# Transformer block with gated linear attention, dilated attention and squared-ReLU MLP

A Trainium2 kernel in Tile, and a series of changes to it. Each change is traced through the code, then its result is given.

The kernel normalises 2048 rows, projects them, runs gated linear attention and a three-branch dilated attention, and then applies the output projection, a squared-ReLU MLP and a final norm. Most of the large products use seven or more block products per group, with operands split into high and low parts for `mm3`, accumulated in the PSUM tags `a`, `c`, `d` and `o`. Almost all SBUF data lives in 25 slots of tag `"u"`, while intermediate rows, weight sums and activations pass through DRAM tiles such as `wtD`, `hTD` and `actD`. Between the output projection and the MLP, a queue `norms` holds two `norm_row` calls and one `norm_sums` call per pair of row tiles, and `next_norm` runs one entry per call. Tracked reads and writes of each tile place the semaphores; the order of first writes in the code decides who gets a slot.

## The inputs

The reference program's inputs, by name, type and shape:

~~~text
x: float32 [1, 2048, 1024]
attn_norm_g: float32 [1, 1024]
w_in: float32 [1, 1024, 3088]
gla_gate_w2: float32 [1, 16, 256]
gla_gate_b: float32 [1, 256]
gla_norm_g: float32 [1, 512]
rel_bias: float32 [32, 8]
w_out: float32 [1, 1024, 1024]
mlp_norm_g: float32 [1, 1024]
w_ff1: float32 [1, 1024, 4096]
w_ff2: float32 [1, 4096, 1024]
final_norm_g: float32 [1024]
~~~

## The kernel

This version passes the check below. Parts that the changes do not touch are left out, as marked.

~~~python
import math
from contextlib import ExitStack
import numpy as np
import concourse.bass as bass
import concourse.tile as tile
from concourse import mybir
from concourse.masks import make_identity
F32 = mybir.dt.float32
FR = mybir.dt.float32r
I32 = mybir.dt.int32
AF = mybir.ActivationFunctionType
OP = mybir.AluOpType
AX = mybir.AxisListType
S = 2048
D = 1024
NT = S // 128
HT = NT // 2
CH = D // 128
FF = 4096
EPS = 1e-6
BIG = 3e38
NEG = 1e30
GQ, GK, GV, GR, DQ, DK, DV = 0, 256, 512, 1024, 1552, 2064, 2576
DIL = (1, 4, 16)
SLOT = 2112
AHEAD, LAG = 3, 2
OTHER = [7, 9, 10, 11, 12, 13] + [14 * k + n for k in (1, 2, 3) for n in (0, 8, 10, 11, 12, 13)]
G0, GE = 8, 56
BANKS = {"a": 2, "c": 3, "d": 2, "o": 1}
SUMS = """14 = a00 + a02
9 = a00 - a20
16 = a12 + 14
20 = a02 + a12
t0 = a10 + 16
13 = a31 - a30
25 = a11 + a31
# ... lines 37 to 57 left out
SUMS = [line.split() for line in SUMS.splitlines()]
EARLY, LATE = 5, 12
SINGLE = {0: "a10", 1: "a13", 2: "a32", 22: "a01"}
PRODUCTS = """1 . =00 +01 | +11
# ... lines 62 to 91 left out
PRODUCTS = [_product(line) for line in PRODUCTS.splitlines()]
NPH = len(PRODUCTS)
RESIDUAL = {(0, 1): 5, (3, 0): 6, (0, 0): 7, (1, 0): 8, (3, 1): 9, (2, 1): 10, (1, 1): 11, (2, 0): 14}
MADE = [int(w[0]) for w in SUMS if w[0][0] != "t"]
AT = {p: i for i, p in enumerate(MADE + list(SINGLE))}
def emit(tc, a, stop=99):
    nc = tc.nc
    V, A, G, T, SP = nc.vector, nc.scalar, nc.gpsimd, nc.tensor, nc.sync
    es = ExitStack()
    const = es.enter_context(tc.tile_pool(name="const", bufs=1))
    up = es.enter_context(tc.tile_pool(name="up", bufs=1))
    psum = es.enter_context(tc.tile_pool(name="psum", bufs=1, space=bass.MemoryType.PSUM))
    dram = es.enter_context(tc.tile_pool(name="dram", bufs=1, space=bass.MemoryType.DRAM))
    def ps(tag):
        return psum.tile([128, 512], F32, name="ps_" + tag, tag=tag, bufs=BANKS[tag])
    def slot(name, dt=F32, n=SLOT):
        return up.tile([128, SLOT], dt, name=name, tag="u", bufs=25)[:, :n]
    def view(t, shape):
        n = int(np.prod(shape))
        names = "abcd"[:len(shape)]
        return t[:, :n].rearrange(f"p ({' '.join(names)}) -> p {' '.join(names)}", **dict(zip(names, shape)))
    def bcast_row(ap, n):
        return bass.AP(tensor=ap.tensor, offset=ap.offset, ap=[[0, 128], [1, n]])
    def mm3(out, sh, sl, mh, ml, first, last, **kw):
# ... lines 116 to 122 left out
    ident = const.tile([128, 128], F32, name="ident")
    make_identity(nc, ident)
    perm = const.tile([128, 128], F32, name="perm")
# ... lines 126 to 128 left out
    pair = const.tile([128, 2], F32, name="pair")
# ... lines 130 to 132 left out
    stats = const.tile([128, 48], F32, name="stats")
    gn = stats[:, 44:]
    stat_at = [0]
    def stat(n=1):
        if stat_at[0] + n > 44:
            stat_at[0] = 0
        s = stats[:, stat_at[0]:stat_at[0] + n]
        stat_at[0] += n
        return s
    def rstd_of(ssq, width, n=1, bias=eps):
        r = stat(n)
        A.activation(r, ssq, AF.Ln, bias=bias, scale=1.0 / width)
        A.activation(r, r, AF.Exp, scale=-0.5)
        return r
    def normed(src, dst, g):
        ss = stat()
        A.activation(dst, src, AF.Square, accum_out=ss)
        r = rstd_of(ss, D)
        V.scalar_tensor_tensor(dst, src, r, g, op0=OP.mult, op1=OP.mult)
    def split_transposed(src, dst, tags="cd"):
        for q in range(2):
            pv = view(ps(tags[q]), (4, 128))
# ... lines 155 to 159 left out
    def T_slots(name, n):
        return [[[view(slot(f"{name}{b}{q}{i}", FR), (4, 512)) for i in range(2)] for q in range(2)] for b in range(n)]
    def T_of(m, t):
        return lambda q: [m[t // 4][q][i][:, :, t % 4 * 128:t % 4 * 128 + 128] for i in range(2)]
    def T_at(m, c, b, cols=slice(0, 512)):
        return [m[b][c // 4][i][:, c % 4, cols] for i in range(2)]
    def log_sigmoid(e, p):
        A.activation(e, p, AF.Abs)
        A.activation(e, e, AF.Exp, scale=-1.0)
        A.activation(e, e, AF.Ln, bias=1.0)
        V.scalar_tensor_tensor(e, p, 0.0, e, op0=OP.min, op1=OP.subtract)
    gqD = dram.tile([2, 128, S], F32, name="gqD")
    gkD = dram.tile([2, 128, S], F32, name="gkD")
    gvD = dram.tile([S, 512], F32, name="gvD")
    srD = dram.tile([S, 512], F32, name="srD")
    glD = dram.tile([S, 256], F32, name="glD")
    qD = [dram.tile([128, 2, S], F32, name=f"qD{p}") for p in range(4)]
    kD = [dram.tile([128, 2, S], F32, name=f"kD{p}") for p in range(4)]
    vD = dram.tile([S, 512], F32, name="vD")
    vN = dram.tile([S, 512], F32, name="vN")
    boD = [[dram.tile([S, 132], F32, name=f"boD{p}_{b}") for b in range(2)] for p in range(4)]
    mixD = dram.tile([S, D], F32, name="mixD")
    hD = dram.tile([S, D], F32, name="hD")
    hTD = dram.tile([2, 7, 4, 128, 512], F32, name="hTD")
    actD = dram.tile([NPH, 128, 8, 2, 256], F32, name="actD")
    rowD = dram.tile([8, 3, 384], F32, name="rowD")
    rbD = [dram.tile([8, 128, 384], F32, name=f"rbD{d}") for d in range(3)]
    x2 = a["x"].rearrange("o s d -> (o s) d")
    misc = slot("misc", FR)
    gB = misc[:, :D].bitcast(F32)
    w2b, w2raw = misc[:, D + 512:D + 768], misc[:50, D + 768:D + 1024]
    gTs = [misc[:, D + 768 + 128 * i:D + 896 + 128 * i] for i in range(2)]
    small = const.tile([128, 96], F32, name="small")
    lows = [misc[:, 2 * D:2 * D + 50], small[:, :50].bitcast(FR)]
    GP = 1056
# ... lines 195 to 203 left out
    NG = len(groups)
    scales = {"dq": -0.125, "gq": 0.125}
    order, linked = (1, 2, 5, 6, 3, 7, 4), (1, 2, 6, 5, 7, 3, 4)
    chained = lambda g: groups[g % NG][2] == 128
    jobs = [(g, j) for g in range(2 * NG) for j in (linked if chained(g) else order)]
# ... lines 209 to 215 left out
    TF = {j: [slot(f"tb{j}", FR) for _ in range(2 if j < 7 else 1)] for j in order}
    xt = slot("xt")
    TF[7].append(slot("wcomb", FR))
    TB = {j: [view(t, (4, 512)) for t in TF[j]] for j in order}
    xs = [t[:, D * q:D * q + D] for t in (xp, bp) for q in range(2)] + [c22[:, :D], last[:, :D]]
    xs += [xt[:, D * q:D * q + D] for q in range(2)]
    gD, wD = dram.tile([1, D], F32, name="gD"), dram.tile([17, 256], F32, name="wD")
    nTD = dram.tile([7, 4, 128, 512], F32, name="nTD")
# ... lines 224 to 268 left out
    FREE = {}
# ... lines 270 to 346 left out
    def block(n, k, t):
# ... lines 348 to 351 left out
        B = TB[((1, 2), (4, 3))[t // 4][k]]
        W = view(first_w[n][k], (2, 4, 256))
# ... lines 354 to 361 left out
    def product(at, i):
# ... lines 363 to 370 left out
        B, W = TB[j], comb(at, w)
# ... lines 372 to 435 left out
    def bias_rows():
        rb, oh, rbo = xp[:33, :8], view(xp[:33, 8:], (3, 384)), view(bp[:8], (3, 384))
        SP.dma_start(rb[:32], a["rel_bias"])
        SP.dma_start(oh, a["c_onehot"])
        V.memset(rb[32:33], NEG)
        yield
        V.tensor_scalar(rb[:32], rb[:32], -1.0, None, op0=OP.mult)
        for d in range(3):
            p = ps("d")
            T.matmul(p[:8, :384], rb, oh[:, d], start=True, stop=True)
            V.tensor_copy(rbo[:, d], p[:8, :384])
        SP.dma_start(rowD, rbo)
        yield
    def spread_bias(d, h):
        row = rowD[h:, d]
        tc.keep_in_program_order(
            SP.dma_start(rbD[d][h:h + 2].rearrange("h p n -> p h n"),
                         bass.AP(tensor=row.tensor, offset=row.offset, ap=[[0, 128], [3 * 384, 2], [1, 384]])))
    def split(hi, lo, src):
        A.activation(hi, src, AF.Copy)
        V.tensor_tensor(lo, src, hi.bitcast(F32), op=OP.subtract)
    def x_load(t, dst):
        SP.dma_start(dst, x2[t * 128:t * 128 + 128])
    X = {}
    def x_stat(t):
# ... lines 461 to 464 left out
        G.tensor_tensor(X[t], r, mhalf, op=OP.pow)
    def x_scale(t, cs=slice(0, D)):
        V.scalar_tensor_tensor(xs[t][:, cs], xs[t][:, cs], X[t], CX[:, cs], op0=OP.mult, op1=OP.mult)
    def transposed(xt, last=None, pin=False, by=ident):
        out = []
        for q in range(2):
# ... lines 471 to 478 left out
    def parts(j, i):
        return [v[:, :, i * 128:i * 128 + 128] for v in TB[j]]
# ... lines 481 to 500 left out
    def last_sums(i):
        b11, t2 = view(xs[i], (4, 128)), view(xs[i + 4][:, 512:], (4, 128))
        V.tensor_tensor(b11, t2, b11, op=OP.subtract)
    def squares(dst, src):
        V.transpose(dst.rearrange("p (g c t) -> p g c t", g=4, t=32), src.rearrange("p (c g t) -> p g c t", g=4, t=32))
    def both_halves(v):
        return [v.rearrange("p (g k n) -> p k g n", g=4, k=2)[:, k] for k in range(2)]
    def load_turned(dst, src, n):
        for g in range(4):
            at = bass.AP(tensor=src.tensor, offset=src.offset + 128 * g + n * 8 * 32 * 512,
                         ap=[[512, 32], [32 * 512, 8], [1, 128]])
            (SP, G)[g % 2].dma_start(view(dst[32 * g:32 * g + 32], (8, 128)), at)
    def split_turned(parts_, src, n, pin=False):
        hi, lo = [v[:, :2048].rearrange("p (c b t) -> p b c t", c=4, t=32)[:, 8 * n:8 * n + 8] for v in parts_]
        r = view(src, (8, 4, 32))
        ins = A.activation(hi, r, AF.Copy)
        if pin:
            tc.keep_in_program_order(ins)
        V.tensor_tensor(lo, r, hi.bitcast(F32), op=OP.subtract)
    def second_half():
        for i in range(4):
            for k in range(2):
                SP.dma_start(xp[:, D * k:D * k + D], token_rows(x2, 8 + 4 * k + i, D))
            yield
            for k in range(2):
                xt = xp[:, D * k:D * k + D]
                ss = stat()
                tc.keep_in_program_order(A.activation(bp[:, :D], xt, AF.Square, accum_out=ss))
                r = rstd_of(ss, D)
                V.scalar_tensor_tensor(xt, xt, r, gB, op0=OP.mult, op1=OP.mult)
            yield
            for k in range(2):
                squares(bp[:, D * k:D * k + D], xp[:, D * k:D * k + D])
                yield
            (b11, b21), (b12, b22) = both_halves(bp[:, :D]), both_halves(bp[:, D:2 * D])
            t2, t4, t3 = [view(xp[:, 512 * q:], (4, 128)) for q in range(3)]
            V.tensor_tensor(b12, b12, b11, op=OP.subtract)
            V.tensor_tensor(t2, b22, b12, op=OP.subtract)
            for j, v in ((2, b21), (1, b11), (5, b12), (6, t2), (3, b22), (4, t4), (7, t3)):
                if j == 5:
                    yield
                    V.tensor_tensor(t4, b21, t2, op=OP.subtract)
                    V.tensor_tensor(t3, t2, b11, op=OP.subtract)
                SP.dma_start(view(nTD[j - 1, i], (4, 128)), v)
            yield
# ... lines 546 to 596 left out
        def turned(t):
            return transposed(xs[t], by=perm)
# ... lines 599 to 694 left out
    for q in range(2):
        A.activation(w2b[:, 128 * q:128 * q + 128], ident, AF.Copy, scale=0.0)
    A.activation(w2b[:50], w2raw.bitcast(F32), AF.Copy)
    V.tensor_tensor(w2raw, w2raw.bitcast(F32), w2b[:50].bitcast(F32), op=OP.subtract)
    SP.dma_start(w2b[33:50].bitcast(F32), w2raw[33:].bitcast(F32))
    for gT in gTs:
        A.activation(gT, ident, AF.Copy, scale=0.0)
    wo = a["w_out"].rearrange("o (c p) n -> p (o c) n", p=128)
    wsD = {j: dram.tile([2, 128, 2, 2, 512], F32, name=f"wsD{j}") for j in (1, 12)}
    def split_wo():
        raw, pieces = view(slot("wsum"), (2, D)), view(slot("wsplit", FR), (2, 2, 512))
        for c in range(2):
            G.dma_start(raw[:, c], wo[:, c])
        yield
        for n in range(8):
            c, h = divmod(n, 2)
            p = pieces[:, h]
            r = raw[:, c % 2, 512 * h:512 * h + 512]
            w = gn[:, c:c + 1] if c < 4 else 1.0
            tc.keep_in_program_order(A.activation(p[:, 0], r, AF.Copy, scale=w))
            V.scalar_tensor_tensor(p[:, 1], r, w, p[:, 0].bitcast(F32), op0=OP.mult, op1=OP.subtract)
            G.dma_start(wsD[((1, 12), (2, 3))[c // 4][h]][c % 4 // 2, :, c % 2], p.bitcast(F32))
            if h and c < 2:
                G.dma_start(raw[:, c % 2], wo[:, c + 2])
            yield
    of_wo = split_wo()
    other, back, bias = second_half(), [], bias_rows()
    for at in range(7, len(jobs)):
        g = jobs[at][0]
        prep(at + 2)
        if at in (7 * NG - 7, 7 * NG - 6):
            back.extend(reload(2 * (at - 7 * NG + 7) + k) for k in range(2))
        for i in range(4 if groups[g % NG][2] > 128 else 1):
            ready = gated[:]
            product(at, i)()
            for t in ready:
                gate_product(t)
                gated.remove(t)
        if behind and chained(g):
            f, *args = behind.pop(0)
            f(*args)
        if back and at >= 7 * NG - 5:
            back.pop(0)()
            back.pop(0)()
        if at in OTHER:
            next(other)
        if at == 7 * NG + 25:
            next(of_wo)
        if (g - NG, jobs[at][1]) in ((4, 6), (5, 6), (6, 6), (6, 7)):
            for _ in range(2):
                next(of_wo)
        if at == len(jobs) - 14:
            heads = load_head(0)
        if at in (len(jobs) - 13, len(jobs) - 10, len(jobs) - 9):
            next(heads)
        if at in (7 * NG + 3, 7 * NG + 5):
            next(bias)
        if 7 * NG + 7 <= at < 7 * NG + 19:
            spread_bias(2 - (at - 7 * NG - 7) // 4, (at - 7 * NG - 7) % 4 * 2)
# ... lines 754 to 818 left out
    class Unit:
# ... lines 820 to 822 left out
        def scores(self):
# ... lines 824 to 826 left out
            O = self.b.O
# ... lines 828 to 852 left out
        def transpose(self):
            pb = ps("d")
            for i, (src, _, _, _, _) in enumerate(self.blocks):
                T.transpose(pb[:, i * 128:i * 128 + 128], src, ident)
                if i < len(self.blocks) - 1:
                    yield
            w = 128 * len(self.blocks)
            self.pt = work("pt")
            turn[0] ^= 1
            if turn[0]:
                A.activation(self.pt[:, :w], pb[:, :w], AF.Copy)
            else:
                V.tensor_copy(self.pt[:, :w], pb[:, :w])
            yield
# ... lines 867 to 877 left out
    class Branch:
        pass
    def store_branch(pr, br, O, half=1):
        dst = boD[pr][br - 1]
        if br == 1:
# ... lines 883 to 887 left out
    def combine_load(pr, half):
        ts, u = slice(8 * half, 8 * half + 8), slot("cmb")
        R = [view(u[:, 1056 * b:], (8, 132)) for b in range(2)]
# ... lines 891 to 893 left out
    def combine(pr, t0, n, loaded, X):
        ts = slice(t0, t0 + n)
        R = [outs[pr, 0][:, ts], *[r[:, t0 % 8:t0 % 8 + n] for r in loaded]]
        at = (small if t0 < 8 else gst["small"])[:, t0 // 4 % 2 * 48 if n == 4 else 0:]
        E, Z, M = view(at, (3, n, 2)), view(at[:, 6 * n:], (2, n, 2)), view(at[:, 10 * n:], (n, 2))
        nm = [r[:, :, 130:132] for r in R]
        den = [r[:, :, 0:130:129] for r in R]
        W = X if pr == 3 else G
# ... lines 902 to 930 left out
    due, clock = [], [0]
    def issue_later(n, *args):
        due.append((clock[0] + n, args))
    def issue(now):
# ... lines 935 to 994 left out
    def gla_steps():
        gla_decay(0)
        yield
        gla_load(1)
        gla_scores(0)
        yield
        for t in range(NT):
            more = t + 1 < NT
            sg, sr = gst["sg"], gst["sr"][t % 2]
            A.activation(sg, sr, AF.Abs)
            A.activation(sg, sg, AF.Exp, scale=-1.0)
            if more:
                gla_decay(t + 1)
                yield
            st, at, eq, em = gst["SS"], gst["AT"], gst["eq"][t % 2], gst["em"][t % 2]
            gv, sr, o, ss = gst["gv"][t % 2], gst["sr"][t % 2], gst["o"][t % 2], gst["ss"][t % 2]
            po = view(ps("o"), (2, 256))
            for j in range(2):
                for s in range(2):
                    h, oh = 2 * j + s, po[:, j, s * 128:s * 128 + 128]
                    T.matmul(oh, eq[:, j, s], st[:, j], start=True, stop=False)
                    T.matmul(oh, at[:, h], gv[:, h * 128:h * 128 + 128], start=False, stop=True)
            A.activation(o.rearrange("p (j s) e -> p j (s e)", s=2), po, AF.Copy)
            for h in range(4):
                A.activation(gst["sq"], o[:, h], AF.Square, accum_out=ss[:, h:h + 1])
            A.activation(sg, sg, AF.Ln, bias=1.0)
            V.scalar_tensor_tensor(sg, sr, 0.0, sg, op0=OP.min, op1=OP.subtract)
            yield
            if more:
                kn = gst["kn"]
                pk = view(ps("o"), (2, 128))
                for j in range(2):
                    T.transpose(pk[:, j], em[:, j], ident)
                A.activation(kn, pk, AF.Copy)
                gla_load(t + 2)
                gla_load_v(t + 1)
                yield
                gla_scores(t + 1)
            lr = stat(4)
            A.activation(lr, ss, AF.Ln, bias=eps, scale=1.0 / 128)
            A.activation(lr, lr, AF.Copy, scale=-0.5)
            G.tensor_tensor(o, o, view(sr, (4, 128)), op=OP.mult)
            for h in range(4):
                A.activation(sg[:, h * 128:h * 128 + 128], sg[:, h * 128:h * 128 + 128], AF.Exp, bias=lr[:, h:h + 1])
            yield
            V.tensor_tensor(o, o, view(sg, (4, 128)), op=OP.mult)
            issue_later(4, token_rows(mixD, t, D, width=512), o.rearrange("p h e -> p (h e)"))
            if more:
                pi, w = view(ps("o"), (2, 256)), gst["w"][1 - t % 2]
                for j in range(2):
                    T.matmul(pi[:, j], kn[:, j], gv[:, j * 256:j * 256 + 256], start=True, stop=True)
                for s in range(2):
                    r = slice(64 * s, 64 * s + 64)
                    V.tensor_tensor(st[r], st[r], pi[r, :, s * 128:s * 128 + 128], op=OP.add)
                for j in range(2):
                    A.activation(st[:, j], st[:, j], AF.Copy, scale=w[:, j:j + 1])
                yield
    WO, WB = {}, {}
    def block_view(j, c):
        if (j, c // 2) not in WB:
            WB[j, c // 2] = view(slot(f"wb{j}", FR), (2, 2, 512))
        return [WB[j, c // 2][:, c % 2, i] for i in range(2)]
# ... lines 1057 to 1063 left out
        return block_view(j, c)
    def load_wo(c):
        if isinstance(c, tuple):
            load_parts(*c)
        else:
            raw = slot("woraw")[:, :D]
            SP.dma_start(raw, wo[:, c])
            w = WO[c - 4] = view(slot("wo", FR), (2, D))
            split(w[:, 0], w[:, 1], raw)
    wtD = dram.tile([4, 128, 2 * D], F32, name="wtD")
    def sum_wo(c):
        raw = slot("wtsum")
        for k in range(2):
            SP.dma_start(raw[:, D * k:D * k + D], wo[:, c + 4 * k])
        yield
        A.activation(raw[:, :D], raw[:, :D], AF.Copy, scale=gn[:, c:c + 1])
        yield
        b11, b12, b21, b22 = [raw[:, 512 * k:512 * k + 512] for k in range(4)]
        for n, (dst, x, y) in enumerate(((b12, b12, b11), (b22, b22, b12), (b21, b21, b22), (b11, b22, b11))):
            G.tensor_tensor(dst, x, y, op=OP.subtract)
            if n < 3:
                yield
        issue_later(4, wtD[c], raw[:, :2 * D])
        yield
    def mix_wo(c):
        raw = slot("wtraw")
        for k in range(2):
            (G if c else SP).dma_start(raw[:, D * k:D * k + D], wtD[c, :, D * k:D * k + D])
        for k, j in ((1, 5), (3, 6), (2, 4), (0, 7)):
            split(*block_view(j, c), raw[:, 512 * k:512 * k + 512])
    list(heads)
    for part in range(4):
        pack_q(0, 2, part)
    ring["pes"], ring["pts"] = view(slot("pe"), (4, 512)), view(slot("pt"), (4, 512))
    vs = {}
    for d in (2, 1, 0):
        load_bias(d)
# ... lines 1101 to 1103 left out
    def alternate(*streams):
        streams = list(streams)
        while streams:
            for x in list(streams):
                if next(x, streams) is streams:
                    streams.remove(x)
    def before(b):
        pr, hh = divmod(b.h, 2)
        if (pr, b.br) not in outs:
            outs[pr, b.br] = view(slot(f"O{b.br}"), (NT, 132))
        b.head, b.O = pairs[b.h], outs[pr, b.br]
# ... lines 1115 to 1121 left out
    plan = {}
    def at_unit(n, *f):
        plan.setdefault(n, []).append(f)
    got, running = {}, {}
    def combine_at(pr, t0, n, at, steps):
        if at is not None:
            at_unit(at + AHEAD, lambda: got.update({(pr, t0 // 8): combine_load(pr, t0 // 8)}))
        def step():
            if (pr, t0) not in running:
                running[pr, t0] = combine(pr, t0, n, got[pr, t0 // 8], V if pr == 3 and t0 % 8 else G)
            next(running[pr, t0], None)
        for k in steps:
            at_unit(k + AHEAD, step)
    for pr in range(4):
# ... lines 1136 to 1138 left out
        for hh, br in seq:
            b = Branch()
            b.h, b.br = 2 * pr + hh, br
            m = 4 if br == 2 else 2
            first = len(units)
            if br:
                for part in range(4) if first else ():
                    at_unit(first - 4 + part, pack_q, b.h, br, part)
            if br == 2 and first:
                pieces = load_head(b.h)
                for n in (13, 11, 8):
                    at_unit(first - n, lambda p: next(p), pieces)
                if hh == 0:
                    for half in range(2):
                        combine_at(pr - 1, 8 * half, 8, first - 2 + 7 * half, [first + 4 + 7 * half + n for n in range(8)])
            if (pr, br) != (3, 0):
                for n in range(0, NT, m):
                    units.append(Unit(b, range(n, n + m)))
            elif hh:
                for n in range(0, NT, 4):
                    for w in (was, b):
                        units.extend(Unit(w, range(n + k, n + k + 2)) for k in (0, 2))
                for n, at in ((0, 8), (4, 15), (8, 14), (12, 18)):
                    combine_at(3, n, 4, first + 5 + n // 8 if n % 8 == 0 else None, [first + at + k for k in range(4)])
            was = b
    NU = len(units)
    sums_wo = [x for c in range(4) for x in [sum_wo(c)] * 6]
    for n, x in enumerate(sums_wo):
        at_unit(8 + AHEAD + 2 * n, next, x)
    for i in range(8):
        at_unit(NU - 28 + 3 * i + AHEAD, load_wo, (4, (1, 0), (12, 0), 5, (1, 1), (12, 1), 6, 7)[i])
    gla = gla_steps()
    for k in range(-AHEAD, NU + LAG):
        tr, pv, sc = iter(()), iter(()), iter(())
        if 0 <= k < NU:
            tr = units[k].transpose()
        if 0 <= k - LAG:
            u = units[k - LAG]
            u.b.v = vs[u.b.h // 2, u.b.br]
            pv = u.values()
        if k + AHEAD < NU:
            u = units[k + AHEAD]
            if u.ns[0] == 0:
                before(u.b)
            sc = u.scores()
        issue(k)
        for f, *args in plan.get(k + AHEAD, ()):
            f(*args)
        alternate(pv, sc, tr)
        if k >= G0 and (k - G0) * GE // 100 > (k - G0 - 1) * GE // 100:
            next(gla, None)
        if 0 <= k - LAG:
            u = units[k - LAG]
            if u.ns[-1] == NT - 1:
                after(u.b)
            elif u.ns[-1] == HT - 1 and u.b.h % 2 and u.b.br == 1:
                store_branch(u.b.h // 2, 1, u.b.O, 0)
    for _ in gla:
        pass
    for k in range(NU + LAG + AHEAD, max(plan) + 1):
        for f, *args in plan.get(k, ()):
            f(*args)
    issue(NU + 99)
    if stop <= 2:
        es.close()
        return
    gs, bb = slot("gs"), slot("bb")
    gM, scr = gs[:, :D], gs[:, D:2 * D]
    hb4 = [v for k in range(2) for v in both_halves(bb[:, D * k:D * k + D])]
    rb, TF, TB = [], {}, {}
    norms = []
    def store_T(t, *which):
        half, i = t // HT, t % 4
        for j, q in which:
            SP.dma_start(view(hTD[half, j - 1, i], (4, 128)), hb4[q] if isinstance(q, int) else q)
    def norm_row(h, t):
        ss = stat()
        A.activation(scr, h, AF.Square, accum_out=ss)
        r = rstd_of(ss, D)
        V.scalar_tensor_tensor(scr, h, r, gM, op0=OP.mult, op1=OP.mult)
        k = t % HT // 4
        squares(bb[:, D * k:D * k + D], scr)
        store_T(t, *(((1, 0), (2, 1)) if k == 0 else ((3, 3),)))
    def norm_sums(t, x):
        b11, b21, b12, b22 = hb4
        t2, t4, t3 = [view(v, (4, 128)) for v in (x[:, 0, :512], x[:, 0, 512:], x[:, 1, :512])]
        V.tensor_tensor(b12, b12, b11, op=OP.subtract)
        V.tensor_tensor(t2, b22, b12, op=OP.subtract)
        V.tensor_tensor(t4, b21, t2, op=OP.subtract)
        V.tensor_tensor(t3, t2, b11, op=OP.subtract)
        store_T(t, (5, b12), (6, t2), (4, t4), (7, t3))
    turns = [0]
    def token_pieces(half, first, pace):
        parts_at = {}
        for n in range(14):
            parts_at.setdefault(first + n * pace // 100, []).append(n)
        piece = lambda n: rb[n // 2 % 2][:, 1024 * (n % 2):1024 * (n % 2) + 1024]
        def load(n):
            if n < 14:
                load_turned(piece(n), hTD[half, order[n // 2] - 1], n % 2)
        def step(at):
            if at == first - 4:
                while len(rb) < 2:
                    rb.append(slot("rb"))
                for n in range(4):
                    load(n)
            for n in parts_at.get(at, ()):
                j = order[n // 2]
                if j not in TF:
                    TF[j] = [slot(f"hb{j}", FR) for _ in range(2)]
                    TB[j] = [view(v, (4, 512)) for v in TF[j]]
                split_turned(TF[j], piece(n), n % 2)
                load(n + 4)
        return step
    tiles = [8 * half + i + 4 * k for half in range(2) for i in range(4) for k in range(2)]
    mxs, xhs = {}, {}
    def load_mix(p):
        if p < 8:
            u = mxs[p] = view(slot("mx"), (2, D))
            for e in range(2):
                t = tiles[2 * p + e]
                to = D - 128 if t < 8 else D
                for cs in (slice(0, 512), slice(512, to)) if p == 0 else (slice(0, to),):
                    SP.dma_start(u[:, e, cs], mixD[t * 128:t * 128 + 128, cs])
    def load_x(p, pin=False):
        if p < 8:
            u = xhs[p] = view(slot("xh"), (2, D))
            for e in range(2):
                t = tiles[2 * p + e]
                ins = SP.dma_start(u[:, e], x2[t * 128:t * 128 + 128])
                if pin:
                    tc.keep_in_program_order(ins)
    def mix_block(p, e, q, tag):
        t = tiles[2 * p + e]
        pv = view(ps(tag), (4, 128))
        for k in range(4):
            of = mxs[p][:, e, (4 * q + k) * 128:(4 * q + k + 1) * 128]
            T.transpose(pv[:, k], outs[3, 0][:, t, 1:129] if t < 8 and 4 * q + k == 7 else of, ident)
        return pv
    w1 = a["w_ff1"].rearrange("o (c p) n -> p (o c) n", p=128)
    NP = FF // 256
    order = (1, 2, 6, 5, 7, 3, 4)
    apart = [(g, j) for g in range(2) for j in order]
    mixed = [(0, 1), (0, 2), (0, 6), (1, 1), (0, 5), (1, 2), (0, 7), (1, 6), (0, 3), (1, 5), (0, 4), (1, 7), (1, 3), (1, 4)]
    jobs1 = [(g + n, j) for g in range(0, 2 * NP, 2) for n, j in (mixed if g in (0, NP - 2, NP) else apart)]
    raw1, acc1 = [], []
    def load_w1(g, halves=(0, 1)):
        if g < 2 * NP:
            if len(raw1) < 2:
                raw1.append(view(slot("w1raw"), (CH, 256)))
            g0 = g % NP * 256
            for k in halves:
                G.dma_start(raw1[g % 2][:, 4 * k:4 * k + 4], w1[:, 4 * k:4 * k + 4, g0:g0 + 256])
    def prep1(at):
        if at >= len(jobs1):
            return
        g, j = jobs1[at]
        r = raw1[g % 2]
        (a11, a12), (a21, a22) = [[r[:, 4 * k:4 * k + 4, n * 128:n * 128 + 128] for k in range(2)] for n in range(2)]
        c = combs0[at % 4]
        split(c[:, 0], c[:, 1], {1: a11, 2: a12, 6: a11, 5: a21, 7: a11, 3: a12, 4: a22}[j])
        if j == 2:
            V.tensor_tensor(a21, a21, a22, op=OP.add)
            V.tensor_tensor(a11, a21, a11, op=OP.subtract)
            V.tensor_tensor(a12, a12, a11, op=OP.subtract)
        if j == 6:
            V.tensor_tensor(a11, a22, a11, op=OP.subtract)
        if j in (7, 4):
            load_w1(g + 2, (0,) if j == 7 else (1,))
    tags = list("acdcadco")
    def bank():
        tags.append(tags.pop(0))
        return ps(tags[-1])
    xs1, ring1, even, odd, sums1, banks = [], [], [], [], [], {}
    def act_block(name, cs):
        i, k = int(name[1]), int(name[2])
        t, lo = divmod(i, 2)
        return cs[k % 2][:, 2 * (k // 2) + t, 256 * lo:256 * lo + 256]
    def act_sums(half, q, cs, which):
        if not ring1:
            ring1.extend([view(slot("ring1"), (8, 256)), view(xs1[0][:, 1024:], (4, 256))])
        outs_, temps = ring1
        for name, _, x, op, y in which:
            at = MADE.index(int(name)) if name[0] != "t" else None
            value = lambda v: (act_block(v, cs) if v[0] == "a" else temps[:, int(v[1])] if v[0] == "t"
                               else outs_[:, MADE.index(int(v)) % 8])
            dst = temps[:, int(name[1])] if at is None else outs_[:, at % 8]
            V.tensor_tensor(dst, value(x), value(y), op=OP.add if op == "+" else OP.subtract)
# ... lines 1327 to 1329 left out
    def product1(at):
        g, j = jobs1[at]
        half, gh = divmod(g, NP)
        q, par = divmod(gh, 2)
        if not xs1:
            xs1.append(slot("xs1"))
        cs = even if par == 0 else odd
        if len(cs) < (2, 1)[par]:
            cs.append(view(slot("acc1"), (4, 512)))
        C4 = cs[q % len(cs)]
        X = xs1[0][:, 512 * par:512 * par + 512]
        c11, c12, c21, c22 = [C4[:, n] for n in range(4)]
        both = (even[q % len(even)], C4)
        if j in (1, 2, 5):
            banks[par, j] = bank()
        p = banks[par, {6: 1, 7: 1, 4: 1, 3: 5}.get(j, j)]
        B, W = TB[j], combs0[at % 4]
        for c in range(4):
            mm3(p, W[:, 0, c], W[:, 1, c], B[0][:, c], B[1][:, c], c == 0 and j in (1, 2, 5), c == 3,
                skip_group_check=True)
        def square(v):
            A.activation(v, v, AF.Relu)
            A.activation(v, v, AF.Square)
        def single(n):
            for r, name in SINGLE.items():
                if int(name[2]) % 2 == par and 2 * (int(name[2]) // 2) + int(name[1]) // 2 == n:
                    SP.dma_start(actD[AT[r], :, q, half], act_block(name, both))
        if j in (1, 6, 5):
            A.activation(c22 if j == 5 else X, p, AF.Copy)
        elif j == 2:
            V.tensor_tensor(c11, p, X, op=OP.add)
            square(c11)
            single(0)
        elif j == 7:
            V.tensor_tensor(c22, p, c22, op=OP.add)
            square(c22)
            single(3)
        elif j == 3:
            V.tensor_tensor(c12, p, X, op=OP.add)
            square(c12)
            single(1)
            if par:
                sums1.append(act_sums(half, q, both, SUMS[EARLY:LATE]))
        else:
            A.activation(c21, p, AF.Relu)
            A.activation(c21, c21, AF.Square)
            single(2)
            sums1.append(act_sums(half, q, both, SUMS[LATE:] if par else SUMS[:EARLY]))
    def some_sums(n=3):
        for _ in range(n):
            while sums1 and next(sums1[0], 0) == 0:
                sums1.pop(0)
    order = (1, 2, 6, 5, 7, 3, 4)
    combs0, raw0, held0 = [], [], {}
    def raw_block(p, e, q):
        if p < 8:
            if not raw0:
                raw0.append(view(slot("ar"), (4, 4, 128)))
            A.activation(raw0[0][:, 2 * e + q], mix_block(p, e, q, "c"), AF.Copy)
    def prep0(g):
        if g >= 56:
            return
        if not combs0:
            combs0.extend(view(c[:, 1024 * q:], (2, 4, 128)) for c in [slot("mcomb", FR) for _ in range(2)]
                          for q in range(2))
        a11, a12, a21, a22 = [raw0[0][:, n] for n in range(4)]
        j, c = order[g % 7], combs0[g % 4]
        split(c[:, 0], c[:, 1], {1: a11, 2: a12, 6: a11, 5: a21, 7: a11, 3: a12, 4: a22}[j])
        if j == 2:
            V.tensor_tensor(a21, a21, a22, op=OP.add)
            V.tensor_tensor(a11, a21, a11, op=OP.subtract)
            V.tensor_tensor(a12, a12, a11, op=OP.subtract)
        if j == 6:
            V.tensor_tensor(a11, a22, a11, op=OP.subtract)
    def row_done(p, e):
        t = tiles[2 * p + e]
        SP.dma_start(hD[t * 128:t * 128 + 128], xhs[p][:, e])
        norms.append((norm_row, xhs[p][:, e], t))
        if e:
            norms.append((norm_sums, t, xhs[p]))
    def next_norm():
        if norms:
            f, *args = norms.pop(0)
            f(*args)
    def product0(g):
        p, j = g // 7, order[g % 7]
        if j in (1, 2, 5):
            held0[j] = ps({1: "a", 2: "o", 5: "d"}[j])
        b = held0[{6: 1, 7: 1, 4: 1, 3: 5}.get(j, j)]
        c = combs0[g % 4]
        for k in range(4):
            mm3(b, c[:, 0, k], c[:, 1, k], *wo_part(j, k), k == 0 and j in (1, 2, 5), k == 3, skip_group_check=True)
        e, n = {1: (0, 0), 2: (0, 0), 6: (0, 1), 3: (0, 1), 5: (1, 1), 7: (1, 1), 4: (1, 0)}[j]
        x = xhs[p][:, e, 512 * n:512 * n + 512]
        V.tensor_tensor(x, b, x, op=OP.add)
        if j in (3, 4):
            row_done(p, j == 4)
    def plain_rows(p, e):
        m = view(slot("mT", FR), (2, CH, 128))
        for q in range(2):
            split(*[m[:, i, 4 * q:4 * q + 4] for i in range(2)], mix_block(p, e, q, "c"))
        return m
    load_mix(0)
    nxt = plain_rows(0, 0)
    for at in range(4):
        p, e = divmod(at, 2)
        m = nxt
        if at == 0:
            load_x(0, True)
            tc.keep_in_program_order(SP.dma_start(gM, bcast_row(a["mlp_norm_g"], D)))
        if at in (0, 2):
            nxt = plain_rows(p, 1)
            load_mix(p + 1)
            load_x(p + 1)
        if at == 1:
            nxt = plain_rows(1, 0)
        mix_wo(at)
        if at == 3:
            for n in range(4):
                raw_block(2, n % 2, n // 2)
            load_mix(3)
            for g in range(14, 16):
                prep0(g)
        b = [ps("ad"[e]), ps("ad"[e])]
        parts_ = 2 if at < 2 else 1
        for q in range(parts_):
            for n in range(2):
                for c in range(q * CH // parts_, (q + 1) * CH // parts_):
                    mm3(b[n], m[:, 0, c], m[:, 1, c], *wo_part(((1, 12), (2, 3))[c // 4][n], c % 4), c == 0, c == CH - 1)
                if q == parts_ - 1:
                    x = xhs[p][:, e, 512 * n:512 * n + 512]
                    V.tensor_tensor(x, b[n], x, op=OP.add)
        next_norm()
        row_done(p, e)
        if at == 3:
            prep0(16)
    half0, half1 = token_pieces(0, -6, 110), token_pieces(1, 7 * (NP - 2) + 3, 130)
    for g in range(14, 56):
        p, i = divmod(g, 7)
        prep0(g + 3)
        product0(g)
        if i in (0, 1, 5):
            next_norm()
        if i == 2:
            load_x(p + 1)
            raw_block(p + 1, 0, 0)
            raw_block(p + 1, 1, 0)
        if i == 3:
            raw_block(p + 1, 0, 1)
        if i == 4:
            raw_block(p + 1, 1, 1)
            load_mix(p + 2)
        half0(g - 56)
        if g in (49, 53):
            load_w1(int(g > 49))
        if g >= 54:
            prep1(g - 54)
    w2 = a["w_ff2"].rearrange("o (c p) n -> p (o c) n", p=128)
    out2 = a["out"].rearrange("o s d -> (o s) d")
    raw_a, comb_a, raw_b, comb_b, state, fin = [], [], [], [], [], {}
    LAST = 4 * NPH
    def load_a(n, by=SP):
        if n < 2 * NPH:
            p, k = divmod(n, 2)
            if len(raw_a) < 2:
                raw_a.append(view(slot("ra"), (4, 512)))
            by.dma_start(raw_a[n % 2], actD[AT[p], :, 4 * k:4 * k + 4].rearrange("p q h s -> p q (h s)"))
    def prep_a(n):
        if n >= LAST:
            return
        if len(comb_a) < 3:
            comb_a.append(view(slot("ca", FR), (2, 2, 512)))
        c, r = comb_a[n % 3], raw_a[n // 2 % 2][:, n % 2 * 2:n % 2 * 2 + 2]
        if PRODUCTS[n // 4][0] > 0:
            split(c[:, 0], c[:, 1], r)
        else:
            A.activation(c[:, 0], r, AF.Copy, scale=-1.0)
            V.scalar_tensor_tensor(c[:, 1], r, -1.0, c[:, 0].bitcast(F32), op0=OP.mult, op1=OP.subtract)
        if n % 2:
            wanted.append(n // 2 + 2)
# ... lines 1510 to 1539 left out
    def prep_b(n):
# ... lines 1541 to 1545 left out
        split(v[:, 0], v[:, 1], state_of(n))
    def output(C, row, i, late=None, last=False):
        scr = fin["scr"][:, 512 * (i % 2):512 * (i % 2) + 512]
        ss, part = stat(2), stat()
# ... lines 1550 to 1587 left out
    def taken(ph, i, p):
# ... lines 1589 to 1591 left out
        def out_of(k):
            return output([acc2[k, n][:, i] for n in range(2)], 1024 * half + 256 * k + 128 * block, i, late.get(k),
                          ph == NPH - 1 and i == 3)
        rests = [out_of(k) for k in done if k in late]
        for op, k, m in PRODUCTS[ph][3]:
            if began[k, m] == ph:
                if i == 0:
                    acc2[k, m] = view(slot("sum"), (4, 512))
                A.activation(acc2[k, m][:, i], p, AF.Copy, scale=1.0 if op == "+" else -1.0)
                continue
            v = acc2[k, m][:, i]
            V.tensor_tensor(v, v, p, op=OP.add if op == "+" else OP.subtract)
        rests.extend(out_of(k) for k in done if k not in late)
        for rest in rests:
            rest()
    def mm2(p, n, c, i, first):
        l, r = comb_a[n % 3], comb_b[n % 3]
        tk = slice(i * 128, i * 128 + 128)
        mm3(p, l[:, 0, c, tk], l[:, 1, c, tk], r[:, 0, c], r[:, 1, c], first and n % 4 == 0 and c == 0,
            n % 4 == 3 and c == 1, skip_group_check=True)
    for at in range(len(jobs1)):
        prep1(at + 2)
        some_sums(4 if jobs1[at][0] // 2 in (NP // 2 - 1, NP // 2) and at % 14 < 5 else 3)
        product1(at)
        if at in (1, 2, 4):
            next_norm()
        half0(at)
        half1(at)
        n = at + 6 - len(jobs1)
        if n == 0:
            load_a(0)
        if 0 <= n < 4:
            fetch_b(n)
            update_b(n, (V, V))
# ... lines 1626 to 1634 left out
    for ph, (_, chained, _, _) in enumerate(PRODUCTS):
        if not chained:
            held2[ph % 2] = [ps(t) for t in ("acdc", "adco")[ph % 2]]
        P = held2[ph % 2]
        for k in range(4):
# ... lines 1640 to 1683 left out
_INS = ["x", "attn_norm_g", "w_in", "gla_gate_w2", "gla_gate_b", "gla_norm_g", "rel_bias", "w_out",
        "mlp_norm_g", "w_ff1", "w_ff2", "final_norm_g"]
def build(nc, inputs, stop=99):
# ... lines 1687 to 1690 left out
    for name, v in arrays.items():
        aps[name] = nc.dram_tensor(name, v.shape, mybir.dt.from_np(v.dtype), kind="ExternalInput").ap()
    aps["out"] = nc.dram_tensor("out", (1, S, D), F32, kind="ExternalOutput").ap()
# ... lines 1694 to 1704 left out
~~~

## The check

Each version is built for the chip and then run in the instruction-level simulator with its race detector on. The run must end, and the outputs must be finite and agree with the reference within bounds. A version can fail by a data race (a PSUM bank conflict among them), a semaphore race, a deadlock, NaN or inf, wrong values, a read of memory that it has not written, or a refusal by the build. The simulator fills memory that was never written with NaN and refuses most reads of bytes that still belong to an earlier tile. Tile gives a tile its slot at its first write; tiles of one tag take their slots in the order in which the code first writes them, while other ready work may be reordered; a deadlock over slots is found when the kernel is built.

## Change 1, to the kernel above

~~~diff
--- before.py
+++ after.py
@@ -1203,7 +1203,7 @@
         es.close()
         return
     gs, bb = slot("gs"), slot("bb")
-    gM, scr = gs[:, :D], gs[:, D:2 * D]
+    scr = gs[:, :D]
     hb4 = [v for k in range(2) for v in both_halves(bb[:, D * k:D * k + D])]
     rb, TF, TB = [], {}, {}
     norms = []
@@ -1215,7 +1215,7 @@
         ss = stat()
         A.activation(scr, h, AF.Square, accum_out=ss)
         r = rstd_of(ss, D)
-        V.scalar_tensor_tensor(scr, h, r, gM, op0=OP.mult, op1=OP.mult)
+        A.activation(scr, h, AF.Copy, scale=r)
         k = t % HT // 4
         squares(bb[:, D * k:D * k + D], scr)
         store_T(t, *(((1, 0), (2, 1)) if k == 0 else ((3, 3),)))
@@ -1281,22 +1281,36 @@
     apart = [(g, j) for g in range(2) for j in order]
     mixed = [(0, 1), (0, 2), (0, 6), (1, 1), (0, 5), (1, 2), (0, 7), (1, 6), (0, 3), (1, 5), (0, 4), (1, 7), (1, 3), (1, 4)]
     jobs1 = [(g + n, j) for g in range(0, 2 * NP, 2) for n, j in (mixed if g in (0, NP - 2, NP) else apart)]
-    raw1, acc1 = [], []
+    raw1, acc1, gm = [], [], []
     def load_w1(g, halves=(0, 1)):
         if g < 2 * NP:
             if len(raw1) < 2:
-                raw1.append(view(slot("w1raw"), (CH, 256)))
+                t = slot("w1raw")
+                raw1.append(view(t, (CH, 256)))
+                if not gm:
+                    gm.append(t[:, 2048:2048 + CH])
+                    SP.dma_start(gm[0], a["mlp_norm_g"].rearrange("o (c p) -> p (o c)", p=128))
             g0 = g % NP * 256
             for k in halves:
                 G.dma_start(raw1[g % 2][:, 4 * k:4 * k + 4], w1[:, 4 * k:4 * k + 4, g0:g0 + 256])
+    def scale_w1(at):
+        for g in range(2 * NP):
+            late = ((-3, -3, -2, -1, -1, -1, 0, 0) if g == 0 else (-3, -2, -1, -1, 0, 0, 1, 1) if g in (1, NP - 1, NP + 1)
+                    else (-6, -5, -4, -3, -2, -1, 0, 0))
+            for c in range(CH):
+                if jobs1.index((g, 1)) + late[c] == at:
+                    r = raw1[g % 2][:, c]
+                    tc.keep_in_program_order(A.activation(r, r, AF.Copy, scale=gm[0][:, c:c + 1]))
     def prep1(at):
-        if at >= len(jobs1):
+        if at < 0 or at >= len(jobs1):
+            scale_w1(at)
             return
         g, j = jobs1[at]
         r = raw1[g % 2]
         (a11, a12), (a21, a22) = [[r[:, 4 * k:4 * k + 4, n * 128:n * 128 + 128] for k in range(2)] for n in range(2)]
         c = combs0[at % 4]
         split(c[:, 0], c[:, 1], {1: a11, 2: a12, 6: a11, 5: a21, 7: a11, 3: a12, 4: a22}[j])
+        scale_w1(at)
         if j == 2:
             V.tensor_tensor(a21, a21, a22, op=OP.add)
             V.tensor_tensor(a11, a21, a11, op=OP.subtract)
@@ -1436,7 +1450,6 @@
         m = nxt
         if at == 0:
             load_x(0, True)
-            tc.keep_in_program_order(SP.dma_start(gM, bcast_row(a["mlp_norm_g"], D)))
         if at in (0, 2):
             nxt = plain_rows(p, 1)
             load_mix(p + 1)
@@ -1480,9 +1493,9 @@
             raw_block(p + 1, 1, 1)
             load_mix(p + 2)
         half0(g - 56)
-        if g in (49, 53):
-            load_w1(int(g > 49))
-        if g >= 54:
+        if g in (47, 51):
+            load_w1(int(g > 47))
+        if g >= 51:
             prep1(g - 54)
     w2 = a["w_ff2"].rearrange("o (c p) n -> p (o c) n", p=128)
     out2 = a["out"].rearrange("o s d -> (o s) d")
~~~

This change drops the multiplication of the normalised rows by `gM` and instead scales each chunk of `raw1` by `gm`, loaded into the tail of the first `w1raw` tile. Two things are to be checked: whether `scale_w1` scales every chunk exactly once, after its `load_w1` and before its first use in `prep1`, and whether `gs`, first written through `scr`, and the earlier `w1raw` tiles get slots without a deadlock.

`prep1` receives -3 to 1 for `g` = 51 to 55 and then 2 to 225 from `prep1(at + 2)`, so `scale_w1` sees each value once and each chunk matches one value. Group 0, loaded at `g` = 47, has chunks 0 to 3 scaled no later than value -1, for the split of job 0, and chunks 4 to 7 no later than value 0, for job 1. Groups 1, 15 and 17 finish each half one job before its split. The others start six jobs ahead: group 16 loads at 104 and 108 and scales chunk 0 at 106 and chunk 4 at 110. `gm` column `c`, partition `p`, is gain `c * 128 + p`, the weight row it multiplies.

`gs` is first written by `Square` at `at` = 1. Beside it stand four `wo`, eight `wb`, `outs[3, 0]`, two `xh`, one `mx`, two `mT` and one `wtraw`; with `gs` and `bb` that is 21 of 25.

At `g` = 47 fourteen weights, `gs`, `bb`, two `mcomb`, `ar`, two `rb` and two `xh` make 23, so `w1raw` is the 24th. By 51 `wb1` and `wb6` have gone and `hb1` has come: the second `w1raw` makes 23.

Verdict: it passes the check.

Result: the version passed the check.

## Change 2, to the kernel above

~~~diff
--- before.py
+++ after.py
@@ -1468,7 +1468,7 @@
         p, i = divmod(g, 7)
         prep0(g + 3)
         product0(g)
-        if i in (0, 1, 5):
+        if i in (0, 1, 5) and g < 54:
             next_norm()
         if i == 2:
             load_x(p + 1)
@@ -1613,7 +1613,7 @@
         prep1(at + 2)
         some_sums(4 if jobs1[at][0] // 2 in (NP // 2 - 1, NP // 2) and at % 14 < 5 else 3)
         product1(at)
-        if at in (1, 2, 4):
+        if at in (4, 6, 8):
             next_norm()
         half0(at)
         half1(at)
~~~

This change skips `next_norm` from `g` = 54 on in the `product0` loop and moves the three calls of the `product1` loop from 1, 2, 4 to 4, 6, 8. Two things are to be checked: whether the slots of `gs`, `bb` and `xhs[7]` come free before `hb`, `acc1` and `ring1` need them, and whether the remaining calls empty `norms`, so that `hTD[1]` is fully written before `half1` loads it.

54 is 7 * 7 + 5, so the condition drops exactly one call. The `product1` loop then starts with four entries: `norm_sums` of `xhs[6]`, two `norm_row` of `xhs[7]` and `norm_sums` of `xhs[7]`. `xhs[6]` goes at job 4. At job 7 `gs`, `bb`, `xhs[7]`, two `mcomb`, two `rb`, two `w1raw`, `xs1`, two `acc1` and fourteen `hb` make 26, so the last `hb4` tile waits. The call of job 8 needs no new slot and nothing of that tile, and it is the last use of `gs`, `bb` and `xhs[7]`. They go, and `ring1` and the third `acc1` then make 25. The slots suffice.

The calls at 4, 6 and 8 take only the first three entries, and no later call exists. `norm_sums(15, ...)`, with half 1 and `i` = 3, is the only writer of `hTD[1, 3:7, 3]`, and it is never emitted.

At job 102 `half1` runs `load(5)`. `order[2]` is 6, so `load_turned` reads rows 256 to 511 of `hTD[1, 5]`, the blocks `i` = 2 and 3. Block 3 still holds the NaN fill.

Verdict: it produces NaN or inf.

Result: the version produced NaN or inf.

~~~text
NonfiniteError: hTD_106 has 16384 nan elements, 50%
~~~

## Change 3, to the kernel above

~~~diff
--- before.py
+++ after.py
@@ -1613,7 +1613,7 @@
         prep1(at + 2)
         some_sums(4 if jobs1[at][0] // 2 in (NP // 2 - 1, NP // 2) and at % 14 < 5 else 3)
         product1(at)
-        if at in (1, 2, 4):
+        if at in (4, 6, 8):
             next_norm()
         half0(at)
         half1(at)
~~~

This change moves the last three `next_norm` calls, made in the `product1` loop, from jobs 1, 2 and 4 to jobs 4, 6 and 8. Two things are to be checked: whether the 25 slots of tag `"u"` suffice while `gs`, `bb` and `xhs[7]` stay live beside the `hb` and `acc1` tiles, and whether the three calls still complete `hTD[1]` before `half1` loads it.

After `product0(55)` the output weights are finished. Live are `gs`, `bb`, `xhs[7]`, two `mcomb`, two `rb`, two `w1raw` and six `hb`: 15 slots. Job 0 adds `xs1` and two `hb`, job 1 an `acc1`, job 2 two `hb`, job 5 an `acc1` and two `hb`: 24. Job 7 asks for two more, but `gs` has its last use in the `norm_row` of job 6 and goes, so the second `hb4` tile is the 25th.

The entry popped at job 8 is `norm_sums` of `xhs[7]`. It works in place on `bb` and `xhs[7]`, whose last writers are `product0(55)` and the `norm_row` calls of jobs 4 and 6; it first-writes no tile and reads nothing of `TF[4]`; the list `hb4` that it unpacks holds views of `bb`. It needs no slot, and it releases `bb` and `xhs[7]`. `ring1`, first written at job 11, then makes 24, and the third `acc1` 25.

The queue holds three entries after `g` = 55: two `norm_row` and one `norm_sums`. Calls at 4, 6 and 8 pop all of them in that order, so all seven blocks of `hTD[1]` at `i` = 3 are stored. `half1` first loads at job 97, and each load waits for the tracked stores of the bytes it reads.

Verdict: it passes the check.

Result: the version passed the check.

## Change 4, on top of change 1

~~~diff
--- before.py
+++ after.py
@@ -1088,7 +1088,7 @@
     def mix_wo(c):
         raw = slot("wtraw")
         for k in range(2):
-            (G if c else SP).dma_start(raw[:, D * k:D * k + D], wtD[c, :, D * k:D * k + D])
+            SP.dma_start(raw[:, D * k:D * k + D], wtD[c, :, D * k:D * k + D])
         for k, j in ((1, 5), (3, 6), (2, 4), (0, 7)):
             split(*block_view(j, c), raw[:, 512 * k:512 * k + 512])
     list(heads)
@@ -1203,8 +1203,8 @@
         es.close()
         return
     gs, bb = slot("gs"), slot("bb")
-    scr = gs[:, :D]
-    hb4 = [v for k in range(2) for v in both_halves(bb[:, D * k:D * k + D])]
+    gM, scr = gs[:, :D], gs[:, D:2 * D]
+    hb4 = [view(bb[:, 512 * q:], (4, 128)) for q in range(4)]
     rb, TF, TB = [], {}, {}
     norms = []
     def store_T(t, *which):
~~~

This change issues all `wtD` loads of `mix_wo` from `SP`, puts `scr` back in the second part of `gs` beside a `gM` view, and makes `hb4` four contiguous quarters of `bb`. Two things are to be checked: whether every `wtD[c]` store has landed before the `SP` load reads it, and whether each `hb4` view covers the block of `squares`' output that `norm_sums`, `store_T` and `load_turned` take it for.

`wtD` is a tracked DRAM tile, and `issue_later(4, wtD[c], raw[:, :2 * D])` with `issue(NU + 99)` stands before every `mix_wo`. A load on `SP` therefore gets a wait on the store's semaphore, and the Trainium skill's page "DMA: Bandwidth & Descriptors" states that the full count means landed data. `scr` is written by `Square` before use, and the `gM` view is neither read nor written. The first place holds.

`squares` writes `"p (g c t)"` with `g` = 4, eight chunks `c` and `t` = 32, so group `g` fills columns `g * 256` to `g * 256 + 255`. Chunks 0 to 3 of all groups, which `norm_sums` takes as `b11`, are four runs of 128 columns at step 256. `bb[:, 0:512]` instead holds groups 0 and 1 with all eight chunks, and the next quarter groups 2 and 3.

`store_T` copies these quarters and `load_turned` sends block `128 * g` to partitions `32 * g` on. Block 1 of the first quarter is group 0, chunks 4 to 7, but lands on partitions 32 to 63 as group 1, chunks 0 to 3. Six of a row's eight blocks meet the wrong rows of `w_ff1`, and `out` is finite but wrong.

Verdict: it gives wrong values.

Result: the version gave wrong values.

~~~text
output 0 (1, 2048, 1024): relative error 1.189e+00 (under 2e-2 is asked for); farthest at (0, 998, 588): -18.80940055847168 for 31.97134017944336
~~~
